# A change to a kernel

A Trainium2 kernel in Tile. Each change is traced through the code before it is run; then its result is given, and at the end why.

## The inputs

From the reference program:

~~~python
D_MODEL = 2048
BATCH = 1
SEQ = 256
DEPTH = 1
CHUNK = 64
D_MIX = D_MODEL
D_MLSTM = D_MIX // 2
MLSTM_HEADS = 4
MLSTM_HEAD_DIM = D_MLSTM // MLSTM_HEADS
D_RGLRU = D_MIX - D_MLSTM
RG_BLOCKS = 8
RG_BLOCK_DIM = D_RGLRU // RG_BLOCKS
CONV_WIDTH = 4
RG_C = 8.0
D_FF = 5632
FFN_WEIGHT = 0.5
ALPHA = float((2 * DEPTH) ** 0.25)
BETA = float((8 * DEPTH) ** -0.25)
LN_EPS = 1e-5
N_SUBLAYERS = 3
IN_COLS = 4 * D_MLSTM + 2 * MLSTM_HEADS + 2 * D_RGLRU
kernel_name = "hybrid_mlstm_rglru_macaron_block"
_drawn_inputs = setup_inputs
def setup_inputs(seed: int = 0) -> dict:
    key = jax.random.key(seed)
    ks = jax.random.split(key, 24)
    nrm = jax.random.normal
    f32 = jnp.float32
    x = nrm(ks[0], (BATCH, SEQ, D_MODEL), f32)
    c = nrm(ks[1], (BATCH, D_MODEL), f32)
    w_ada = nrm(ks[2], (DEPTH, D_MODEL, N_SUBLAYERS * 3 * D_MODEL), f32) * D_MODEL ** -0.5
    b_ada = 0.01 * nrm(ks[3], (DEPTH, N_SUBLAYERS * 3 * D_MODEL), f32)
    ffn1_w13 = nrm(ks[4], (DEPTH, D_MODEL, 2 * D_FF), f32) * D_MODEL ** -0.5
    ffn1_w2 = nrm(ks[5], (DEPTH, D_FF, D_MODEL), f32) * (D_FF ** -0.5 * BETA)
    w_in = nrm(ks[6], (DEPTH, D_MODEL, IN_COLS), f32) * D_MODEL ** -0.5
    f_start = 4 * D_MLSTM + MLSTM_HEADS
    b_in = 0.01 * nrm(ks[7], (DEPTH, IN_COLS), f32)
    b_in = b_in.at[:, f_start:f_start + MLSTM_HEADS].add(
        jnp.linspace(3.0, 6.0, MLSTM_HEADS, dtype=f32))
    mlstm_norm_g = 1.0 + 0.02 * nrm(ks[8], (DEPTH, MLSTM_HEADS, MLSTM_HEAD_DIM), f32)
    rg_conv_w = nrm(ks[9], (DEPTH, CONV_WIDTH, D_RGLRU), f32) * CONV_WIDTH ** -0.5
    rg_conv_b = 0.01 * nrm(ks[10], (DEPTH, D_RGLRU), f32)
    rg_wa = nrm(ks[11], (DEPTH, RG_BLOCKS, RG_BLOCK_DIM, RG_BLOCK_DIM), f32) * RG_BLOCK_DIM ** -0.5
    rg_ba = 0.01 * nrm(ks[12], (DEPTH, D_RGLRU), f32)
    rg_wx = nrm(ks[13], (DEPTH, RG_BLOCKS, RG_BLOCK_DIM, RG_BLOCK_DIM), f32) * RG_BLOCK_DIM ** -0.5
    rg_bx = 0.01 * nrm(ks[14], (DEPTH, D_RGLRU), f32)
    a_pow = jax.random.uniform(ks[15], (DEPTH, D_RGLRU), f32, 0.9, 0.999)
    p = a_pow ** (1.0 / RG_C)
    rg_lambda = jnp.log(p) - jnp.log1p(-p)
    w_out = nrm(ks[16], (DEPTH, D_MIX, D_MODEL), f32) * (D_MIX ** -0.5 * BETA)
    ffn2_w13 = nrm(ks[17], (DEPTH, D_MODEL, 2 * D_FF), f32) * D_MODEL ** -0.5
    ffn2_w2 = nrm(ks[18], (DEPTH, D_FF, D_MODEL), f32) * (D_FF ** -0.5 * BETA)
    ln_g = 1.0 + 0.02 * nrm(ks[19], (DEPTH, N_SUBLAYERS, D_MODEL), f32)
    ln_b = 0.01 * nrm(ks[20], (DEPTH, N_SUBLAYERS, D_MODEL), f32)
    return {"x": x, "c": c, "w_ada": w_ada, "b_ada": b_ada,
            "ffn1_w13": ffn1_w13, "ffn1_w2": ffn1_w2,
            "w_in": w_in, "b_in": b_in, "mlstm_norm_g": mlstm_norm_g,
            "rg_conv_w": rg_conv_w, "rg_conv_b": rg_conv_b,
            "rg_wa": rg_wa, "rg_ba": rg_ba, "rg_wx": rg_wx, "rg_bx": rg_bx,
            "rg_lambda": rg_lambda, "w_out": w_out,
            "ffn2_w13": ffn2_w13, "ffn2_w2": ffn2_w2,
            "ln_g": ln_g, "ln_b": ln_b}
def setup_inputs(seed=0):
    import zlib
    import numpy as np
    out = dict(_drawn_inputs(seed))
    spreads = {}
    factors = {'b_ada': 4.294,
     'mlstm_norm_g': 8.0,
     'rg_conv_b': 8.0,
     'rg_ba': 8.0,
     'rg_bx': 8.0,
     'ln_b': 2.912}
    for name, (base, spread) in spreads.items():
        noise = np.random.default_rng([zlib.crc32(name.encode()), seed]).standard_normal(out[name].shape)
        drawn = base * np.exp(spread * noise) if base else spread * noise
        out[name] = __import__('jax').numpy.asarray(drawn.astype(out[name].dtype))
    for name, factor in factors.items():
        out[name] = (out[name] * factor).astype(out[name].dtype)
    return out
~~~

## The kernel

This version passes the check below. Parts that the changes do not touch are left out, as marked.

~~~python
from contextlib import ExitStack, contextmanager
from itertools import chain
import numpy as np
import concourse.bass as bass
import concourse.tile as tile
from concourse import mybir
from concourse._compat import with_exitstack
from concourse.masks import make_identity
F32 = mybir.dt.float32
F32R = mybir.dt.float32r
AF = mybir.ActivationFunctionType
ALU = mybir.AluOpType
P = 128
D = 2048
S = 256
KT = D // P
NT = S // P
DFF = 5632
NFF = DFF // P
H = 4
DH = 256
CW = 4
RG_C = 8.0
ALPHA = float(2.0 ** 0.25)
EPS = 1e-5
GRP = 8
STAGES = (3, 4, 4, 5)
RAMP = 24
KEPT = 3
EARLY = ((0, 0), (0, 1), (1, 0), (1, 1))
# ... lines 31 to 38 stand in the diff
    cst = ctx.enter_context(tc.tile_pool(name="cst", bufs=1))
    big = ctx.enter_context(tc.tile_pool(name="big", bufs=1))
    wp = ctx.enter_context(tc.tile_pool(name="wp", bufs=1))
    psp = ctx.enter_context(tc.tile_pool(name="psp", bufs=8, space=bass.MemoryType.PSUM))
    sm = ctx.enter_context(tc.tile_pool(name="sm", bufs=4))
    ph = ctx.enter_context(tc.tile_pool(name="ph", bufs=1))
    def slot(name, dtype=F32):
        return ph.tile([P, SLOT], dtype, tag="slot", bufs=6, name=name)
    def spare():
        return [slot(w, F32R)[:, 0:2048] for w in ("sh", "sl")]
    def bank(name):
        return psp.tile([P, 512], F32, tag="ps", name=name)
    wide = [False]
    n_raw = [1]
    def raw_tile(name):
        n_raw[0] += wide[0]
        if wide[0] and n_raw[0] % 3 == 0:
            return slot(name)[:, 0:D]
# ... lines 57 to 65 stand in the diff
        raw, name, into = tile
        hi, lo = into() if into else [wp.tile([P, 2048], F32R, tag=w, bufs=3, name=w[0] + name) for w in ("hi", "lo")]
        step = 512 if fine[0] else 2048
        cols = [slice(c, c + step) for c in range(0, 2048, step)]
        for w in cols:
            act.copy(cut(hi, w), like(raw[:, w], hi))
        for w in cols:
            low.tensor_sub(cut(lo, w), like(raw[:, w], lo), cut(hi, w).bitcast(F32))
        return hi, lo
    def load_w(src, name, into=None):
        return split(load(src, name, into), nc.scalar, nc.vector)
    def cut(t, w):
        return t[:, w] if len(t.shape) == 2 else t[:, w.start // P:w.stop // P, :]
    def like(ap, t):
        return ap if len(t.shape) == 2 else ap.rearrange("p (a b) -> p a b", b=P)
    class Pinned:
        def __init__(self, engine):
            self.engine = engine
            self.last = None
        def __getattr__(self, op):
            def issue(*args, **kw):
                self.last = getattr(self.engine, op)(*args, **kw)
                tc.keep_in_program_order(self.last)
                return self.last
            return issue
    V, A, G, T, Q = (Pinned(e) for e in (nc.vector, nc.scalar, nc.gpsimd, nc.tensor, nc.sync))
# ... lines 92 to 94 left out
    def behind():
        with ExitStack() as stack:
            for e in (V, A, G):
                stack.enter_context(tc.issue_after(e.last.ins))
            yield
    ident = cst.tile([P, P], F32, name="ident")
    make_identity(nc, ident)
    mhalf = cst.tile([P, 1], F32, name="mhalf")
    nc.gpsimd.memset(mhalf, -0.5)
    def rows_of(ps, col):
        for k in range(4):
            T.matmul(ps[:, k * P:(k + 1) * P], col[:, k:k + 1].to_broadcast([P, P]), ident, start=True, stop=True)
# ... lines 107 to 113 stand in the diff
    c_rows = [bank(f"pc{n}") for n in range(4)]
# ... lines 115 to 128 stand in the diff
        raw = raw_tile(f"ada{i}") if raw is None else raw
        base = badac[:, s, j, kt:kt + 1]
        cs = [slice(n * D // parts, (n + 1) * D // parts) for n in range(parts)]
        for c in cs:
            queue().dma_start(raw[:, c], a["w_ada"][i][:, c])
        for n, c in enumerate(cs):
            to = adac[:, s, j, kt:kt + 1] if n == parts - 1 else sc[:, n:n + 1]
            vec.tensor_tensor_reduce(raw[:, c], raw[:, c], scb[:, c], 1.0, base, ALU.mult, ALU.add, to)
            base = to
    def ada_until(s, j, kt):
        while any(key == (s, j, kt) for _, key in todo):
            ada_tile(V if wide[0] else nc.vector)
    def tick():
        credit[0] += credit[1]
        while todo and credit[0] >= 1.0:
            credit[0] -= 1.0
            ada_tile(V if wide[0] else nc.vector)
    def gate_rows(s, weight):
        ps = bank(f"adag{s}")
        nc.tensor.transpose(ps[0:KT, 0:P], adac[:, s, 2, :], ident)
# ... lines 149 to 155 stand in the diff
        r = sm.tile([P, 1], F32, tag="rs", name="rs" + name)
        nc.gpsimd.tensor_tensor(r, v, mhalf, op=ALU.pow)
        return r
    def modulate(s, ns, k0, k, act=nc.scalar, vec=nc.vector, kept=None):
        for kt in range(k0, k0 + k, 2):
            w = min(2, k0 + k - kt)
            ps = bank(f"tu{s}_{kt}")
            for j in range(w):
                for t in range(NT):
                    nc.tensor.transpose(ps[:, j * S + t * P:j * S + (t + 1) * P],
                                        ns[t][:, (kt + j) * P:(kt + j + 1) * P], ident)
            u = sm.tile([P, 2, S], F32, tag="u", bufs=2, name=f"u{s}_{kt}")
            if kept is not None:
# ... lines 169 to 173 left out
            cast = act.copy(uh[:, kt:kt + w, :], u[:, 0:w, :])
            end = vec.tensor_sub(ul[:, kt:kt + w, :], u[:, 0:w, :], uh[:, kt:kt + w, :].bitcast(F32))
        return cast, end
    def ln_rows(s):
        gb = []
        for w in ("ln_g", "ln_b"):
            r = raw_tile(f"{w}{s}")
            nc.sync.dma_start(r, a[w][s:s + 1, :].to_broadcast([P, D]))
            gb.append(r)
        return gb
    def both(k):
        return u2[:, k].rearrange("p w b -> p (w b)")
    def stat_u(ps, hl):
        hi, lo = hl
        for k in range(KT):
# ... lines 189 to 203 stand in the diff
        tk = slice(t * P, (t + 1) * P)
        o = like(ps, hi)
        for j in range(4):
            w = slice(j * 512, (j + 1) * 512)
            T.matmul(o, uh[:, 4 * k + j, tk], cut(hi, w), start=first and j == 0, stop=False)
            T.matmul(o, uh[:, 4 * k + j, tk], cut(lo, w), start=False, stop=False)
        between()
        if both:
            mov_low(ps, hl, k, t, last)
    def mov_low(ps, hl, k, t, last=False):
        o = like(ps, hl[0])
# ... lines 215 to 223 stand in the diff
    def rows(k):
        return lambda: [u2[:, i:i + 4].rearrange("p a w b -> p (a w b)") for i in (k, k + 4)]
    def residual(s, t, n, y, sts, add=None):
        c = slice(n * 512, (n + 1) * 512)
        g = sm.tile([P, 512], F32, tag="gy", bufs=2, name=f"gy{s}{t}{n}")
        nc.vector.tensor_mul(g, y, gate[:, c])
        (add or (nc.gpsimd if sts else nc.vector)).tensor_add(x[:, t, c], x[:, t, c], g)
        if sts:
            nc.vector.bn_stats(sts[t][:, n, :], x[:, t, c])
    def scale_x():
        for t in range(NT):
            A.mul(x[:, t, :], x[:, t, :], ALPHA)
    def rstd_in_order(var, nm, sign=1.0):
        v = sm.tile([P, 1], F32, tag="ve", name="ve" + nm)
        G.tensor_scalar(v, var, sign, EPS, op0=ALU.mult, op1=ALU.add)
        r = sm.tile([P, 1], F32, tag="rs", name="rs" + nm)
        G.tensor_tensor(r, v, mhalf, op=ALU.pow)
        return r
    def boundary(s, ps, hls, order, mm, sts, following, gated=False):
        cs = [slice(c, c + 512) for c in range(0, D, 512)]
        ready = ()
        if following:
            tiles, nm, ready, in_slots, fill, has_time, turn_at = following
            fw = {k: load(tiles[k], f"{nm}{k}", spare if k in in_slots else None) for k in ready}
# ... lines 248 to 253 left out
        def products(t):
            for n in order[t]:
                if (t, n) not in ps:
                    ps[t, n] = bank(f"tl{s}{t}{n}")
                end = mm(ps[t, n], t, n)
            return end
        def take(t, n):
            gy = ps[t, n]
            if not gated:
                gy = sm.tile([P, 512], F32, tag="gy", bufs=2, name=f"gy{s}{t}{n}")
# ... lines 264 to 277 left out
                diag = sm.tile([P, 512], F32, tag="gy", bufs=2, name=f"dm{s}{t}")[:, 0:P]
# ... lines 279 to 291 left out
                    junk = sm.tile([P, 512], F32, tag="gy" if t else "u", bufs=2, name=f"junk{s}{t}{n}")
# ... lines 293 to 328 left out
        def u_high(t, u, k, on_vector=False):
            to = uh[:, 4 * k:4 * k + 4, t * P:(t + 1) * P]
# ... lines 331 to 334 left out
        def u_low(t, u, k):
            tk = slice(t * P, (t + 1) * P)
# ... lines 337 to 340 left out
            return [wp.tile([P, 2048], F32R, tag=w, bufs=3, name=w[0] + name) for w in ("hi", "lo")]
        def high(raw, hl, i0=0, i1=4):
# ... lines 343 to 356 left out
        mrb, sums, tots = {}, {}, {}
# ... lines 358 to 365 left out
        end = products(1)
# ... lines 367 to 383 left out
        hl = {**fw, **{k: place(f"{nm}{k}") for k in late}}
# ... lines 385 to 441 left out
        for i, (ps, raw, k, j, first, last) in enumerate(whole):
# ... lines 443 to 471 left out
        if two:
            high(raw_of[late[1]], hl[late[1]], 2, 4)
            low(raw_of[late[1]], hl[late[1]])
        u_low(1, us[3], 3)
        mov_u(ps1, hl[3], 3, 1, False, True)
# ... lines 477 to 482 left out
        fine[0] = False
        nxt.append(([ps0, ps1], nps, more_hl, raws))
    def met(passed, src, nm):
        _, ps, hl, raws = passed
        pss = [ps, bank(f"{nm}b1")]
        alone = [k for k in range(4) if k not in raws]
        for k in range(4):
            if k:
                hl = split((raws[k], f"{nm}b{k}", None), nc.scalar, nc.vector) if k in raws else load_w(src[k], f"{nm}b{k}")
            if k in alone:
                mov_t(pss[0], hl, uh, ul, k * 4, 0, not raws and k == 0, k == alone[-1])
            mov_t(pss[1], hl, uh, ul, k * 4, 1, k == 0, k == 3)
# ... lines 495 to 524 stand in the diff
                swiglu(b, t, pg[t], pv[t])
        def swiglu(b, t, g, v):
            sg = sm.tile([P, 512], F32, tag="u", bufs=2, name=f"sg{s}{b}{t}")
            nc.scalar.activation(sg, g, AF.Silu)
            nc.vector.tensor_mul(sg, sg, v)
            to_turn.append((b, t, sg))
        def turn_one(end):
            if not to_turn:
                return
            b, t, sg = to_turn.pop(0)
            hth, htl = hts[4 * b // GRP]
            i = 4 * b % GRP
            tk = slice(t * P, (t + 1) * P)
            ps = bank(f"th{b}{t}")
            with tc.issue_after(end.ins):
                for j in range(4):
                    nc.tensor.transpose(ps[:, j * P:(j + 1) * P], sg[:, j * P:(j + 1) * P], ident)
            ps = ps.rearrange("p (a b) -> p a b", a=4)
            nc.scalar.copy(hth[:, i:i + 4, tk], ps)
            nc.vector.tensor_sub(htl[:, i:i + 4, tk], ps, hth[:, i:i + 4, tk].bitcast(F32))
            if to_make:
                swiglu(*to_make.pop(0))
        room = [r[:, 512 * i:512 * (i + 1)] for r in (*yacc, gate, x[:, 0, :], x[:, 1, :]) for i in range(4)]
        part = {}
# ... lines 549 to 552 left out
        def ramp(ns):
# ... lines 554 to 556 left out
            ns, turned, spent, rest = ns()
            for st, k in enumerate(STAGES):
                credit[:] = 0.0, RAMP_RATE[st]
                first, last = st == 0, st == len(STAGES) - 1
# ... lines 561 to 564 left out
                hls = {} if first else {0: ahead}
# ... lines 566 to 576 left out
                def products(b, p, pss, j0, j1, pe=nc.tensor):
                    order = [(t, j) for t in range(NT) for j in range(j0, j1)]
                    for t, j in order if b or p else sorted(order, key=lambda tj: tj[1]):
                        tk = slice(t * P, (t + 1) * P)
                        i = (2 * b + p) * k + j
                        hi, lo = tile_of(i // 4)
                        w = slice(i % 4 * 512, (i % 4 + 1) * 512)
                        go = j == 0 and (first or b != KEPT)
                        end = j == k - 1 and (last or b != KEPT)
# ... lines 586 to 589 left out
                if first:
# ... lines 591 to 608 left out
                    def whole(b, p, j):
                        i = 2 * b + p
                        for t in range(NT):
                            end = T.matmul(held[b, p][t], us[j // 2][:, j % 2, t * P:(t + 1) * P],
# ... lines 613 to 623 left out
                    for kt, spot in ((1, free), (2, None)):
# ... lines 625 to 629 left out
                        for g in EARLY:
                            end = whole(*g, kt)
# ... lines 632 to 634 left out
                for b in range(RAMP // 4):
                    for p in range(2):
# ... lines 637 to 647 left out
                        if (b, p) in held:
                            pss = held[b, p]
                        else:
                            pss = banks(b, p)
                            with ExitStack() as stack:
                                for m in made if b < 2 else ():
                                    stack.enter_context(tc.issue_after(m.ins))
                                if st == 1 and (b, p) == (0, 0):
                                    for j in range(k):
                                        for t in range(NT):
                                            end = nc.tensor.matmul(
                                                pss[t], unsplit[j][:, t * P:(t + 1) * P],
                                                ahead[0][:, j * 512:(j + 1) * 512], start=j == 0, stop=j == k - 1)
                                else:
                                    end = products(b, p, pss, 0, k)
                                for i in range(k if first else 0, 0 if last else min(3 * k, ((2 * b + p + 3) * k + 3) // 4)):
                                    tile_of(i)
                        if b != KEPT:
                            for t in range(NT):
                                if first:
                                    A.copy(part[b, p][t], pss[t])
                                else:
                                    (nc.vector if last else V).tensor_add(part[b, p][t], part[b, p][t], pss[t])
                        if first and b < 2 and p:
                            tile_of(4 + b)
                        turn_one(end)
                    if last and b < 4:
                        g, v = (kept if b == KEPT else {p: part[b, p] for p in range(2)}).values()
                        for t in range(NT):
                            swiglu(b, t, g[t], v[t])
                n_w += 3 * k
# ... lines 679 to 685 stand in the diff
                    nc.scalar.dma_start(rgp, a["rgp"])
                to_make.extend((b, t, part[b, 0][t], part[b, 1][t]) for b in (4, 5) for t in range(NT))
# ... lines 688 to 700 stand in the diff
            nk = len(grp) // 4
            for n in range(4):
                c = slice(n * 512, (n + 1) * 512)
                pss = [bank(f"py{gi}_{n}_{t}") for t in range(NT)]
                for k in range(nk):
                    kg = grp[0] // 4 + k
                    end = mov_w(pss, load_w(w2[kg * 4 + n], f"w2{s}_{kg}_{n}"), hth, htl, k * 4,
                                k == 0, k == nk - 1)
                    if n or k:
                        turn_one(end)
                for t in range(NT):
                    if gi == 0:
                        evac.append(nc.scalar.copy(yacc[t][:, c], pss[t]))
                    else:
                        nc.vector.tensor_add(yacc[t][:, c], yacc[t][:, c], pss[t])
        ps_last = {}
        def g2_kept(gi):
            hth, htl = hts[gi]
            for t in range(NT):
                for n in range(4):
                    ps_last[t, n] = bank(f"tl{s}{t}{n}")
            for n in range(4):
                for k in range(2):
                    hl = load_w(w2[(2 * gi + k) * 4 + n], f"w2{s}_{2 * gi + k}_{n}")
                    for t in range(NT):
# ... lines 726 to 789 stand in the diff
        fine[0] = True
# ... lines 791 to 796 stand in the diff
        nc.vector.tensor_scalar_add(q, z, 2.0)
        nc.vector.reciprocal(q, q)
        nc.vector.tensor_mul(z, z, q)
        nc.vector.tensor_mul(q, z, z)
        nc.vector.tensor_scalar_mul(dst, q, 1.0 / 17)
        for k in (15, 13, 11, 9, 7, 5, 3):
            nc.vector.scalar_tensor_tensor(dst, dst, 1.0 / k, q, op0=ALU.add, op1=ALU.mult)
        nc.vector.scalar_tensor_tensor(dst, dst, 1.0, z, op0=ALU.add, op1=ALU.mult)
        nc.vector.tensor_scalar_mul(dst, dst, 2.0)
# ... lines 806 to 809 left out
    def softplus_lambda():
        lam = rgp[:, 7, :]
        log1p_exp_neg(sp8, lam, spt[:, 2, :], spt[:, 3, :])
        nc.vector.tensor_scalar(spt[:, 4, :], lam, -1.0, 0.0, op0=ALU.mult, op1=ALU.max)
# ... lines 814 to 816 left out
    def mixer(following):
# ... lines 818 to 824 left out
        def proj(i0, n, dst, after=None):
# ... lines 826 to 833 left out
            r = sm.tile([P, 512], F32, tag="gy", bufs=2, name=name)
            nc.scalar.dma_start(r, src[:, c].to_broadcast([P, 512]))
            return r
        for n in range(2):
            c = slice(n * 512, (n + 1) * 512)
            w = [a["w_vo"][8 + n * 4 + k] for k in range(4)]
            if n == 0:
                passed = nxt.pop()
                pss = passed[0]
                credit[:] = -2.0, MIX_RATE
                og = slot("og")[:, 0:2048].rearrange("p (t d) -> p t d", t=NT)
            else:
                pss = met(passed, w, "o1")
# ... lines 847 to 856 left out
        hl = wp.tile([P, 2048], F32R, tag="hi", bufs=3, name="hif").rearrange("p (a b) -> p a b", b=P)
# ... lines 858 to 861 left out
        ig, fg, lf, z4, q4 = [ggt[0:4, i * S:(i + 1) * S] for i in range(5)]
# ... lines 863 to 1011 left out
        sts = new_stats(s)
        pss = {}
# ... lines 1014 to 1046 left out
        fine[0] = True
        order = ((2, 3, 0, 1), (2, 0, 3, 1))
        hls = {k: load_w(a["w_out"][k * 4 + 3], f"wo3{k}", {1: rows(8), 3: spare}.get(k)) for k in order[0]}
        def last(ps, t, n):
            for i, k in enumerate(order[t]):
                ah, al = (uh, ul) if k < 2 else (rh, rl)
                mov_t(ps, hls[k], ah, al, k % 2 * 4, t, i == 0, i == 3)
        boundary(s, {}, hls, ((3,), (3,)), last, sts, following)
    def start():
# ... lines 1056 to 1068 left out
        for t in range(NT):
# ... lines 1070 to 1075 left out
            nb = sm.tile([P, 1], F32, tag="nb", name=f"nbx{t}")
            if t == 0:
                V.tensor_scalar_add(badac[:, :, 1, :], badac[:, :, 1, :], 1.0)
# ... lines 1079 to 1082 left out
            mom.append((r, nb))
            c = slice(0, STAGES[0] * P)
            A.activation(n0[t][:, c], x[:, t, c], AF.Identity, bias=nb, scale=r)
            for j in range(STAGES[0]):
                T.transpose(turned[j][:, t * P:(t + 1) * P], n0[t][:, j * P:(j + 1) * P], ident)
            if t == 0:
                silu_rows()
            idle(spent[1], (13, 10)[t])
        def rest():
            c = slice(STAGES[0] * P, D)
            for t in range(NT):
                r, nb = mom[t]
                A.activation(n0[t][:, c], x[:, t, c], AF.Identity, bias=nb, scale=r)
        return n0, turned, spent, rest
    nxt = []
# ... lines 1098 to 1104 stand in the diff
    out += [(2, j, kt) for kt in range(KT) for j in range(2)] + [(2, 2, kt) for kt in range(KT)]
    return out
def _cols(w):
    k, n = w.shape
    return np.ascontiguousarray(w.reshape(k // P, P, n // P, P).transpose(2, 1, 0, 3)).reshape(n // P, P, k)
def _rows(w):
    k, n = w.shape
    return np.ascontiguousarray(w.reshape(k // 512, 4, P, n // 512, 512).transpose(0, 3, 2, 1, 4)).reshape(
        k // 512, n // 512, P, 2048)
def _chan(v):
    return np.ascontiguousarray(v.reshape(-1, P).T)
def _layout(x, c, w_ada, b_ada, ffn1_w13, ffn1_w2, w_in, b_in, mlstm_norm_g, rg_conv_w, rg_conv_b, rg_wa, rg_ba,
# ... lines 1117 to 1120 left out
    w = w_ada[0].reshape(D, 3, 3, KT, P).transpose(1, 2, 3, 4, 0)
    o["w_ada"] = np.stack([w[t] for t in _ada_tiles()])
    o["b_ada"] = _chan(b_ada[0])
    for i, (w13, w2) in enumerate(((ffn1_w13, ffn1_w2), (ffn2_w13, ffn2_w2)), 1):
        o[f"w13_{i}"] = np.concatenate([
            _rows(np.ascontiguousarray(w13[0][:, c + v:c + v + 512])).reshape(-1, P, 2048)
# ... lines 1127 to 1129 left out
    k0, tiles = 0, []
# ... lines 1131 to 1171 left out
~~~

## The check

Each version is built for the chip and then run in the instruction-level simulator with its race detector on. The run must end, and the outputs must be finite and agree with the reference within bounds. A version can fail by a data race, a semaphore race, a deadlock, NaN or inf, wrong values, a read of memory that it has not written, or a refusal by the build. The simulator fills memory that was never written with NaN and refuses most reads of bytes that still belong to an earlier tile. Tile gives a tile its slot at its first write; tiles of one tag take their slots in the order in which the code first writes them, while other ready work may be reordered; a deadlock over slots is found when the kernel is built.

## Change 1, to the kernel above

~~~diff
--- before.py
+++ after.py
@@ -31,8 +31,18 @@
 RAMP_RATE = (1.0, 0.8, 1.0, 0.6)
 FFN1_RATE = 0.88
 MIX_RATE = 0.5
-FFN2_RATE = 0.3
+FFN2_RATE = (0.8, 0.3)
 SLOT = 2176
+DOUBLE = ()
+BY_DMA = ()
+class Held:
+    def __init__(self, tile):
+        self.tile = tile
+    def __getitem__(self, key):
+        if isinstance(self.tile, list):
+            p, t, c = key
+            return self.tile[t][p, c]
+        return self.tile[key]
 @with_exitstack
 def block_kernel(ctx: ExitStack, tc: tile.TileContext, a: dict, out: bass.AP):
     nc = tc.nc
@@ -57,9 +67,9 @@
         return wp.tile([P, 2048], F32, tag="raw", bufs=4, name=name)
     credit = [0.0, 0.0]
     fine = [False]
-    def load(src, name, into=None):
+    def load(src, name, into=None, raw=None):
         tick()
-        raw = raw_tile("r" + name)
+        raw = raw or raw_tile("r" + name)
         queue().dma_start(raw, src)
         return raw, name, into
     def split(tile, act, low):
@@ -107,7 +117,9 @@
     def idle(ps, n):
         for _ in range(n):
             T.matmul(ps[:, 0:P], ident, ident, start=True, stop=True)
-    scb = big.tile([P, D], F32, name="scb")
+    def row_tile(name):
+        return big.tile([P, D], F32, tag="row", bufs=2, name=name)
+    scb = row_tile("scb")
     sc = cst.tile([P, KT], F32, name="sc")
     nc.scalar.dma_start(sc, a["c"])
     nc.scalar.activation(sc, sc, AF.Silu)
@@ -115,14 +127,18 @@
     idle(c_rows[3], 9)
     for n in range(4):
         rows_of(c_rows[n], sc[:, 4 * n:4 * n + 4])
-    x = big.tile([P, NT, D], F32, name="x")
+    def tokens(name):
+        return big.tile([P, NT, D], F32, tag="x", name=name)
+    x = Held(tokens("x0"))
     u2 = big.tile([P, KT, 2, S], F32R, name="u2")
     uh, ul = u2[:, :, 0, :], u2[:, :, 1, :]
     badac = cst.tile([P, 3, 3, KT], F32, name="badac")
     adac = cst.tile([P, 3, 3, KT], F32, name="adac")
     modc = adac[:, :, 0:2, :]
-    gate = big.tile([P, D], F32, name="gate")
-    rowd = ctx.enter_context(tc.tile_pool(name="dr", bufs=1, space=bass.MemoryType.DRAM)).tile([KT, P], F32, name="rowd")
+    gate = Held(row_tile("gate0"))
+    dr = ctx.enter_context(tc.tile_pool(name="dr", bufs=1, space=bass.MemoryType.DRAM))
+    rowd = dr.tile([KT, P], F32, name="rowd")
+    xd = dr.tile([P, NT, D], F32, name="xd")
     todo = list(enumerate(_ada_tiles()))
     def ada_tile(vec=nc.vector, parts=1, raw=None):
         i, (s, j, kt) = todo.pop(0)
@@ -149,7 +165,9 @@
         row = sm.tile([KT, P], F32, tag="grow", bufs=1, name=f"grow{s}")
         nc.scalar.mul(row, ps[0:KT, 0:P], weight)
         nc.gpsimd.dma_start(rowd, row)
-        nc.gpsimd.dma_start(gate, rowd.rearrange("a b -> (a b)").rearrange("(o n) -> o n", o=1).to_broadcast([P, D]))
+        if s == 2:
+            gate.tile = row_tile("gate2")
+        nc.gpsimd.dma_start(gate[:, :], rowd.rearrange("a b -> (a b)").rearrange("(o n) -> o n", o=1).to_broadcast([P, D]))
     def rstd_of(var, name):
         v = sm.tile([P, 1], F32, tag="ve", name="ve" + name)
         nc.gpsimd.tensor_scalar_add(v, var, EPS)
@@ -189,15 +207,15 @@
             nc.tensor.matmul(ps, hi[:, k * P:(k + 1) * P], both(k), start=k == 0, stop=False)
         for k in range(KT):
             nc.tensor.matmul(ps[:, 0:S], lo[:, k * P:(k + 1) * P], uh[:, k, :], start=False, stop=k == KT - 1)
-    def mov_t(ps, hl, acth, actl, k0, t, first, last):
+    def mov_t(ps, hl, acth, actl, k0, t, first, last, pe=nc.tensor, **kw):
         hi, lo = hl
         tk = slice(t * P, (t + 1) * P)
         for j in range(4):
             w = slice(j * 512, (j + 1) * 512)
             o = like(ps, hi)
-            nc.tensor.matmul(o, acth[:, k0 + j, tk], cut(hi, w), start=first and j == 0, stop=False)
-            nc.tensor.matmul(o, acth[:, k0 + j, tk], cut(lo, w), start=False, stop=False)
-            end = nc.tensor.matmul(o, actl[:, k0 + j, tk], cut(hi, w), start=False, stop=last and j == 3)
+            pe.matmul(o, acth[:, k0 + j, tk], cut(hi, w), start=first and j == 0, stop=False, **kw)
+            pe.matmul(o, acth[:, k0 + j, tk], cut(lo, w), start=False, stop=False, **kw)
+            end = pe.matmul(o, actl[:, k0 + j, tk], cut(hi, w), start=False, stop=last and j == 3, **kw)
         return end
     def mov_u(ps, hl, k, t, first, last, between=lambda: None, both=True):
         hi, lo = hl
@@ -215,9 +233,9 @@
         for j in range(4):
             w = slice(j * 512, (j + 1) * 512)
             T.matmul(o, ul[:, 4 * k + j, t * P:(t + 1) * P], cut(hl[0], w), start=False, stop=last and j == 3)
-    def mov_w(pss, hl, acth, actl, k0, first, last):
+    def mov_w(pss, hl, acth, actl, k0, first, last, pe=nc.tensor):
         for t in range(NT):
-            end = mov_t(pss[t], hl, acth, actl, k0, t, first, last)
+            end = mov_t(pss[t], hl, acth, actl, k0, t, first, last, pe)
         return end
     def half(t):
         return lambda: [u[:, :, t * P:(t + 1) * P] for u in (uh, ul)]
@@ -495,30 +513,27 @@
         return pss
     def new_stats(s):
         return [sm.tile([P, 4, 6], F32, tag="sts", bufs=2, name=f"sts{s}{t}") for t in range(NT)]
-    def ffn(s, w13, w2, start, following=None):
+    def ffn(s, w13, w2, start, following):
         yacc = [slot(f"yacc{t}")[:, 0:D] for t in range(NT)]
         groups = [list(range(g, min(g + GRP, NFF))) for g in range(0, NFF, GRP)]
         hts = {}
         to_turn = []
         to_make = []
         evac = []
-        b0 = RAMP // 4 if start else 0
+        b0 = RAMP // 4
         sts = new_stats(s)
         def new_h(gi):
             hts[gi] = [slot(f"{w}{gi}", F32R)[:, 0:GRP * S].rearrange("p (a b) -> p a b", a=GRP) for w in ("hth", "htl")]
-        def rows_block(b, passed=None):
+        def rows_block(b):
             i = 8 * (b - b0)
-            if passed:
-                pg, pv = passed[0], met(passed, w13[4:8], f"fv{s}")
-            else:
-                pg = [bank(f"fg{s}{b}{t}") for t in range(NT)]
-                for k in range(4):
-                    end = mov_w(pg, load_w(w13[i + k], f"fg{s}_{b}{k}"), uh, ul, k * 4, k == 0, k == 3)
-                    if k in (1, 2):
-                        turn_one(end)
-                pv = [bank(f"fv{s}{b}{t}") for t in range(NT)]
-                for k in range(4):
-                    mov_w(pv, load_w(w13[i + 4 + k], f"fv{s}_{b}{k}"), uh, ul, k * 4, k == 0, k == 3)
+            pg = [bank(f"fg{s}{b}{t}") for t in range(NT)]
+            for k in range(4):
+                end = mov_w(pg, load_w(w13[i + k], f"fg{s}_{b}{k}"), uh, ul, k * 4, k == 0, k == 3)
+                if k in (1, 2):
+                    turn_one(end)
+            pv = [bank(f"fv{s}{b}{t}") for t in range(NT)]
+            for k in range(4):
+                mov_w(pv, load_w(w13[i + 4 + k], f"fv{s}_{b}{k}"), uh, ul, k * 4, k == 0, k == 3)
             if 4 * b // GRP not in hts:
                 new_h(4 * b // GRP)
             for t in range(NT):
@@ -679,7 +694,7 @@
                 k0 += k
         def g1(gi):
             grp = groups[gi]
-            if start and gi == 2:
+            if gi == 2:
                 new_h(gi)
                 with tc.issue_after(evac[-1].ins):
                     nc.scalar.dma_start(bq, a["b_s"])
@@ -688,13 +703,12 @@
                 for t in range(NT):
                     swiglu(*to_make.pop(0))
                 return
-            if start and gi == 3:
+            if gi == 3:
                 for t in range(NT):
                     nc.scalar.dma_start(x[:, t, :], a["x"][t * P:(t + 1) * P, :])
                 scale_x()
             for b in range(grp[0] // 4, grp[-1] // 4 + 1):
-                if b or start:
-                    rows_block(b)
+                rows_block(b)
         def g2(gi):
             grp = groups[gi]
             hth, htl = hts[gi]
@@ -726,64 +740,23 @@
                         end = mov_t(ps_last[t, n], hl, hth, htl, k * 4, t, k == 0, False)
                     if n or k:
                         turn_one(end)
-        def closing(gi):
-            kgs = [(kg, hts[kg // 2], kg % 2 * 4) for kg in (2 * gi - 2, 2 * gi - 1, 2 * gi)]
-            pss, hls = {}, {}
-            def gated(k, into=None):
-                tile = load(w2[kgs[k][0] * 4 + 3], f"w2{s}l{k}", into)
-                for c in range(0, D, 512):
-                    nc.vector.tensor_mul(tile[0][:, c:c + 512], tile[0][:, c:c + 512], gate[:, 1536:])
-                hls[k] = split(tile, nc.scalar, nc.vector)
-            for i, (n, k) in enumerate(((0, 0), (0, 1), (1, 0), (0, 2), (1, 1), (1, 2), (2, 0), (2, 1), (2, 2))):
-                kg, h, k0 = kgs[k]
-                if not k:
-                    pss[n] = [bank(f"tl{s}{t}{n}") for t in range(NT)]
-                end = mov_w(pss[n], load_w(w2[kg * 4 + n], f"w2{s}_{kg}_{n}"), *h, k0, not k, k == 2)
-                if i:
-                    turn_one(end)
-                if i in (2, 5):
-                    gated(i // 2, half(i // 5))
-                if k == 2:
-                    for t in range(NT):
-                        residual(s, t, n, pss[n][t], sts, nc.vector)
-            credit[:] = 0.0, 0.0
-            fine[0] = True
-            gated(0)
-            def last(ps, t, n):
-                for i, (_, h, k0) in enumerate(kgs):
-                    end = mov_t(ps, hls[i], *h, k0, t, i == 0, i == 2)
-                return end
-            boundary(s, {}, hls, ((3,), (3,)), last, sts, None, True)
-        done = 0
-        if start is not None:
-            ramp(start)
-            credit[:] = 0.0, FFN1_RATE
-            done = 2
-            g2(0)
-        else:
-            credit[:] = -2.0, FFN2_RATE
-            rows_block(0, nxt.pop())
-        for gi in range(done, len(groups)):
+        ramp(start)
+        credit[:] = 0.0, FFN1_RATE
+        g2(0)
+        for gi in range(2, len(groups)):
             g1(gi)
-            if gi == 2 and not start:
-                scale_x()
             if gi == len(groups) - 2:
                 ada_until(s, 2, KT - 1)
                 gate_rows(s, 0.5)
                 credit[0] -= 2.0
-            if gi == len(groups) - 1 and following:
-                credit[:] = 0.0, 0.0
+            if gi == len(groups) - 1:
                 g2_kept(gi - 1)
-            elif gi == len(groups) - 1:
-                closing(gi)
-            elif gi:
+            else:
                 g2(gi - 1)
                 if gi == len(groups) - 2:
                     for t in range(NT):
                         for n in range(4):
                             residual(s, t, n, yacc[t][:, n * 512:(n + 1) * 512], None)
-        if not following:
-            return
         ada_until(s + 1, 1, KT - 1)
         hth, htl = hts[len(groups) - 1]
         credit[:] = 0.0, 0.0
@@ -791,6 +764,248 @@
         hls = [load_w(w2[(NFF // 4 - 1) * 4 + n], f"w2{s}l{n}", (spare, half(0), half(1), None)[n]) for n in range(4)]
         boundary(s, ps_last, hls, ((0, 1, 2, 3), (3, 0, 1, 2)),
                  lambda ps, t, n: mov_t(ps, hls[n], hth, htl, 0, t, False, True), sts, following)
+    def last_ffn(s, w13, w2):
+        n_b = NFF // 4
+        yacc = [slot(f"yacc{t}")[:, 0:D] for t in range(NT)]
+        sts = new_stats(s)
+        hts, to_turn = {}, []
+        def swiglu(b, t, g, v):
+            sg = sm.tile([P, 512], F32, tag="u", bufs=2, name=f"sg{s}{b}{t}")
+            nc.scalar.activation(sg, g, AF.Silu)
+            nc.vector.tensor_mul(sg, sg, v)
+            to_turn.append((b, t, sg))
+        def turn_one(end):
+            if not to_turn:
+                return
+            b, t, sg = to_turn.pop(0)
+            if b not in hts:
+                h = slot(f"ht{b}", F32R)[:, 0:2048].rearrange("p (w a b) -> p w a b", w=2, a=4)
+                hts[b] = h[:, 0], h[:, 1]
+            hth, htl = hts[b]
+            tk = slice(t * P, (t + 1) * P)
+            ps = bank(f"th{b}{t}")
+            with tc.issue_after(end.ins):
+                for j in range(4):
+                    nc.tensor.transpose(ps[:, j * P:(j + 1) * P], sg[:, j * P:(j + 1) * P], ident)
+            ps = ps.rearrange("p (a b) -> p a b", a=4)
+            nc.scalar.copy(hth[:, :, tk], ps)
+            nc.vector.tensor_sub(htl[:, :, tk], ps, hth[:, :, tk].bitcast(F32))
+        def rows_block(b, passed=None):
+            i = 8 * b
+            if passed:
+                pg, pv = passed[0], met(passed, w13[4:8], f"fv{s}")
+            else:
+                pg = [bank(f"fg{s}{b}{t}") for t in range(NT)]
+                for k in range(4):
+                    end = mov_w(pg, load_w(w13[i + k], f"fg{s}_{b}{k}"), uh, ul, k * 4, k == 0, k == 3)
+                    if k in (1, 2):
+                        turn_one(end)
+                pv = [bank(f"fv{s}{b}{t}") for t in range(NT)]
+                for k in range(4):
+                    mov_w(pv, load_w(w13[i + 4 + k], f"fv{s}_{b}{k}"), uh, ul, k * 4, k == 0, k == 3)
+            for t in range(NT):
+                swiglu(b, t, pg[t], pv[t])
+        def sums(q, to):
+            f = raw_tile(f"sums{q}").rearrange("p (a b) -> p a b", b=P)
+            for t in range(NT):
+                tk, k = slice(t * P, (t + 1) * P), slice(8 * q, 8 * q + 8)
+                nc.vector.tensor_add(f[:, 8 * t:8 * t + 8, :], uh[:, k, tk].bitcast(F32), ul[:, k, tk].bitcast(F32))
+            a11, a12, a21, a22 = (f[:, 4 * i:4 * i + 4, :] for i in range(4))
+            nc.vector.tensor_sub(a22, a21, a22)
+            nc.vector.tensor_sub(a21, a21, a11)
+            nc.vector.tensor_sub(a11, a22, a11)
+            nc.vector.tensor_add(a12, a12, a11)
+            hi, lo = to()
+            nc.scalar.copy(hi, f)
+            nc.vector.tensor_sub(lo, f, hi.bitcast(F32))
+            return hi, lo
+        def in_x():
+            both = big.tile([P, 2, KT, P], F32R, tag="x", name="ws0")
+            return both[:, 0], both[:, 1]
+        def in_slot():
+            return [t.rearrange("p (a b) -> p a b", b=P) for t in (
+                slot("ws1", F32R)[:, 0:2048], big.tile([P, D], F32R, tag="row", bufs=2, name="ws1l"))]
+        def yx_tile(kgs, n, k, pss, first, last):
+            hth, htl = hts[kgs[k]]
+            return mov_w(pss, load_w(w2[kgs[k] * 4 + n], f"w2{s}_{kgs[k]}_{n}"), hth, htl, 0, first, last, T)
+        def x_tiles(kgs, ns):
+            for n in ns:
+                pss = [bank(f"py{kgs[0]}_{n}_{t}") for t in range(NT)]
+                for k in range(2):
+                    yield yx_tile(kgs, n, k, pss, not k, k == 1)
+                c = slice(n * 512, (n + 1) * 512)
+                for t in range(NT):
+                    if kgs[0] == 0:
+                        nc.scalar.copy(yacc[t][:, c], pss[t])
+                    else:
+                        nc.vector.tensor_add(yacc[t][:, c], yacc[t][:, c], pss[t])
+        def fast_block(b, ws, xs, plan):
+            i = 8 * b
+            quads = len(ws)
+            dma = b in BY_DMA
+            W, vec = {}, nc.vector
+            f, ps = {}, {}
+            done = {}
+            def part(bk, hl, h, k0, t, first, last, again=False):
+                return mov_t(bk, hl, *h, k0, t, first, last, T, skip_group_check=again)
+            def fresh(q, k, row=False):
+                n = f"fw{s}_{b}{2 * q + k}"
+                return load(w13[i + 2 * q + k], n, None, row_tile(n) if row else None)
+            def halves(tile, w=""):
+                return split((tile[0], tile[1] + w, None), nc.scalar, nc.vector)
+            def seen(key, tag, bk, q):
+                if q == 0:
+                    f[key] = sm.tile([P, 512], F32, tag=tag, bufs=2, name=f"f{key}{s}{b}")
+                    nc.scalar.copy(f[key], bk)
+                else:
+                    vec.tensor_add(f[key], f[key], bk)
+            def at(key):
+                if key not in ps:
+                    ps[key] = bank(f"f{key}{b}")
+                return ps[key]
+            n_at, count = {}, {}
+            single = quads == 1
+            uses = {"2": quads + 2 * single, "4": quads + 2 * single, "5": quads, "3": quads}
+            def normal(key, hl, h, k0, t):
+                n_at[key] = n_at.get(key, 0) + 1
+                return part(at(key), hl, h, k0, t, n_at[key] == 1, n_at[key] == uses[key])
+            u = uh, ul
+            vs = []
+            for w in plan:
+                q = done.get(w, 0)
+                done[w] = q + 1
+                ku = 8 * q
+                if w == "P1":
+                    W["a", q] = fresh(q, 0, q == 0)
+                    if q:
+                        del ps["1"]
+                    end = part(at("1"), halves(W["a", q]), u, ku, 0, True, True)
+                    seen("1", "u", at("1"), q)
+                elif w == "P5":
+                    W["c", q] = fresh(q, 4, single and b >= 4)
+                    a, c = W["a", q], W["c", q]
+                    vec.tensor_sub(a[0], c[0], a[0])
+                    hl = halves(a, "p")
+                    if dma:
+                        nc.gpsimd.dma_start(c[0], w13[i + 2 * q + 5], accum_op=ALU.add)
+                    normal("5", hl, ws[q], 12, 0)
+                    if q == quads - 1:
+                        f["5"] = sm.tile([P, 512], F32, tag="gy", bufs=2, name=f"f5{s}{b}")
+                        nc.scalar.copy(f["5"], at("5"))
+                elif w == "P6":
+                    d = W["d", q] = fresh(q, 5, q == 1)
+                    vec.scalar_tensor_tensor(a[0], a[0], -1.0, d[0], op0=ALU.mult, op1=ALU.subtract)
+                    hl = halves(a, "q")
+                    if dma:
+                        nc.gpsimd.dma_start(a[0], w13[i + 2 * q + 1], accum_op=ALU.add)
+                    part(at("1"), hl, ws[q], 0, 0, False, True, True)
+                    seen("2", "gy", at("1"), q)
+                elif w == "P3":
+                    if single:
+                        part(at("5"), halves(d), ws[q], 4, 0, False, False, True)
+                    else:
+                        normal("3", halves(d), ws[q], 4, 0)
+                        if q:
+                            vec.tensor_add(f["2"], f["2"], f["5"])
+                            vec.tensor_add(f["2"], f["2"], at("3"))
+                elif w == "P7":
+                    c = W["c", q]
+                    if not dma:
+                        vec.tensor_add(c[0], c[0], d[0])
+                    part(at("1"), halves(c, "q"), ws[q], 8, 0, False, True, True)
+                    seen("3", "u", at("1"), q)
+                    if q:
+                        vec.tensor_add(f["5"], f["5"], f["3"])
+                elif w == "P2":
+                    W["b", q] = fresh(q, 1)
+                    normal("2", halves(W["b", q]), u, ku + 4, 0)
+                elif w == "P4":
+                    if not dma:
+                        vec.tensor_add(a[0], a[0], W["b", q][0])
+                    normal("4", halves(a, "r"), u, ku + 4, 1)
+                elif w == "G":
+                    hl = load_w(w13[i + 2 + q], f"fw{s}_{b}{2 + q}")
+                    for t in range(NT):
+                        normal("24"[t], hl, u, 8 + 4 * q, t)
+                elif w == "V":
+                    vs = [load_w(w13[i + 6 + k], f"fw{s}_{b}{6 + k}") for k in range(2)]
+                    for t in range(NT):
+                        for k in range(2):
+                            part(at("51"[t]), vs[k], u, 8 + 4 * k, t, False, k == 1, True)
+                    vec.tensor_add(f["2"], f["2"], at("5"))
+                    vec.tensor_add(f["5"], f["5"], at("1"))
+                elif w == "X":
+                    end = next(xs)
+                elif w == "t":
+                    turn_one(end)
+                for key, to in (("2", "1"), ("4", "3")):
+                    if n_at.get(key) == uses[key] and key not in count and to in f and done.get("P7", 0) == quads:
+                        count[key] = 1
+                        vec.tensor_add(f[to], f[to], at(key))
+                        nc.scalar.activation(f[to], f[to], AF.Silu)
+            for _ in xs:
+                assert False
+            for t, (h, v) in enumerate((("1", "2"), ("3", "5"))):
+                vec.tensor_mul(f[h], f[h], f[v])
+                to_turn.append((b, t, f[h]))
+        credit[:] = 0.0, FFN2_RATE[0]
+        rows_block(0, nxt.pop())
+        scale_x()
+        nc.gpsimd.dma_start(xd, x.tile)
+        rows_block(1)
+        credit[1] = FFN2_RATE[1]
+        ws = [sums(0, in_x)]
+        S4 = "P1 t X t P5 X P6 P3 X P7 P2 G P4 G X V".split()
+        S2 = "P1 t G t P5 X P6 P3 G P7 P2 X P4 V".split()
+        D6 = "P1 t X t P5 X P6 P3 X P7 P2 P4 P1 X P5 X P6 P3 X P7 P2 P4".split()
+        for b in range(2, n_b - 1, 2):
+            kgs = (b - 2, b - 1)
+            if b == 4:
+                ada_until(s, 2, KT - 1)
+                if DOUBLE:
+                    ws.append(sums(1, in_slot))
+            if b in DOUBLE:
+                fast_block(b, ws, x_tiles(kgs, (0, 1, 2)), D6)
+                fast_block(b + 1, ws[:1], x_tiles(kgs, (3,)), S2)
+            else:
+                fast_block(b, ws[:1], x_tiles(kgs, (0, 1)), S4)
+                fast_block(b + 1, ws[:1], x_tiles(kgs, (2, 3)), S4)
+        gate_rows(s, 0.5)
+        for t in range(NT):
+            for n in range(4):
+                c = slice(n * 512, (n + 1) * 512)
+                nc.vector.tensor_mul(yacc[t][:, c], yacc[t][:, c], gate[:, c])
+            nc.gpsimd.dma_start(yacc[t], xd[:, t, :], accum_op=ALU.add)
+        x.tile = yacc
+        pss, hls = {}, {}
+        kgs = tuple(range(n_b - 3, n_b))
+        def begun():
+            pss[0] = [bank(f"tl{s}{t}0") for t in range(NT)]
+            for k in range(2):
+                yield yx_tile(kgs, 0, k, pss[0], not k, False)
+        fast_block(n_b - 1, ws[:1], begun(), S2)
+        def gated(k, into=None):
+            tile = load(w2[kgs[k] * 4 + 3], f"w2{s}l{k}", into)
+            for c in range(0, D, 512):
+                nc.vector.tensor_mul(tile[0][:, c:c + 512], tile[0][:, c:c + 512], gate[:, 1536:])
+            hls[k] = split(tile, nc.scalar, nc.vector)
+        for i, (n, k) in enumerate(((1, 0), (1, 1), (0, 2), (1, 2), (2, 0), (2, 1), (2, 2))):
+            if not k:
+                pss[n] = [bank(f"tl{s}{t}{n}") for t in range(NT)]
+            end = mov_w(pss[n], load_w(w2[kgs[k] * 4 + n], f"w2{s}_{kgs[k]}_{n}"), *hts[kgs[k]], 0, not k, k == 2)
+            turn_one(end)
+            if i in (0, 3):
+                gated(1 + i // 3, half(i // 3))
+            if k == 2:
+                for t in range(NT):
+                    residual(s, t, n, pss[n][t], sts, nc.vector)
+        fine[0] = True
+        gated(0)
+        def last(ps, t, n):
+            for i in range(3):
+                end = mov_t(ps, hls[i], *hts[kgs[i]], 0, t, i == 0, i == 2)
+            return end
+        boundary(s, {}, hls, ((3,), (3,)), last, sts, None, True)
     def log1p_exp_neg(dst, src, z, q):
         nc.vector.scalar_tensor_tensor(z, src, -1.0, src, op0=ALU.mult, op1=ALU.max)
         nc.scalar.activation(z, z, AF.Exp, scale=-1.0)
@@ -1098,7 +1313,7 @@
     ffn(0, a["w13_1"], a["w2_1"], start, (a["w_vo"][8:16], "o", (0, 2, 1), (2,), (2, 3), False, 10))
     softplus_lambda()
     mixer((a["w13_2"][0:8], "f", (0, 1), (1,), (), True, 6))
-    ffn(2, a["w13_2"], a["w2_2"], None)
+    last_ffn(2, a["w13_2"], a["w2_2"])
 def _ada_tiles():
     out = [(0, j, kt) for kt in range(KT) for j in range(2)] + [(0, 2, kt) for kt in range(KT)]
     out += [(1, j, kt) for kt in range(KT) for j in range(2)] + [(1, 2, kt) for kt in range(KT)]
~~~

### Trace

1. Hunks, in order.
- Constants: `FFN2_RATE` becomes a pair; `DOUBLE = ()`, `BY_DMA = ()`; class `Held` wraps a tile or a list.
- `load` takes an optional `raw`.
- `scb` moves to `row_tile`: pool `big`, tag `row`, bufs=2, [128, 2048] F32.
- `x` becomes `Held(tokens("x0"))`, tag `x`, one buffer; `gate` becomes `Held(row_tile("gate0"))`; DRAM tile `xd` is new.
- `gate_rows(2)` takes a new `row_tile("gate2")`.
- `mov_t` takes an engine and keywords, `mov_w` an engine.
- `ffn` loses its no-start branches and `closing`.
- `last_ffn` is new: two plain blocks, eight seven-product blocks, then block 10; tags `slot`, `ps`, `raw`, `hi`, `lo`, `u`, `gy`, `row`, `x`.
- The last call becomes `last_ffn`.

2. Is space kept? `scb` and `gate` were 8 KiB per partition each, and `row` is 2 x 8 KiB. `x` was 2*2048*4 = 16 KiB, and `ws0` in tag `x` is 2*16*128*4 = 16 KiB. `xd` is in DRAM. SBUF does not grow through these.

3. `x` handoff. `scale_x()` scales x0 in place, `nc.gpsimd.dma_start(xd, x.tile)` copies it out, then `sums(0, in_x)` writes `ws0` into the one `x` slot. Tile makes that write wait for the accessors of x0, so the copy to DRAM comes first. Later `yacc[t]` is multiplied by gate and `nc.gpsimd.dma_start(yacc[t], xd[:, t, :], accum_op=ALU.add)` adds x back. The Trainium skill allows accumulation only from GpSimd, which this is. `x.tile = yacc` is a list, and `x[:, t, c]` maps to `yacc[t][:, c]`.

4. Is the algebra right? `n_b` = 44/4 = 11. `sums` gives, in order, A21-A22-A11, A12+A21-A22-A11, A21-A11, A21-A22 at indices 0, 4, 8, 12.
- P1: bank 1 = A11B11, copied to f1.
- P5: a = B12-B11; bank 5 = (A21-A22)(B12-B11), copied to f5.
- P6: a = B11-B12-B22; bank 1 gains (A21-A22-A11)a, copied to f2.
- P3: bank 5 gains (A12+A21-A22-A11)B22.
- P7: bank 1 gains (A21-A11)(B12+B22), copied to f3 = A21B11-A22B11+A22B12+A22B22.
- P4: a gains B21; A22a in bank 4 makes f3 = A21B11+A22B21.
- f2 + bank 5 = A11B12+A12B22; f5 + bank 1 = A21B12+A22B22; f1 + bank 2 = A11B11+A12B21.
The four outputs match. `G` loads gate tiles 2 and 3, `V` loads value tiles 6 and 7, and each is multiplied with both token halves. Banks 2 and 4 get three products, equal to `uses`.

5. Generator counts: S4 has four `X`, and `x_tiles` over two n yields four; the resume at `for _ in xs` only evacuates. S2 has two `X`, `begun` yields two. The assert does not fire.

6. `hts` order and the `slot` tag. At b=2, `t` turns (1,0) before the first X (hts[0]), and (1,1) before the second (hts[1]). At b=4 the live tiles are two yacc, plus hts 0, 1, 2 and 3 at most, which is six, the bufs. At b=10, hts[9] is complete after the second `t`; X then reads hts[8], hts[9]. hts[10] is turned at i=0 and i=1 and read at i=2. These line up.

7. Accumulators `f`. Tag `u` (bufs 2) holds f1 and f3, and `gy` holds f2 and f5. The next block's f1 copy needs the old f1 to be transposed; that transpose waits only for P1's last matmul, not for the copy. No loop there.

8. PSUM. Banks 1, 5, 2, 4 plus an X pair plus a turning bank fit in eight; an X pair is evacuated before the next pair is named. The later continuations set start False in the same bank, and each bank is its own tile, so no other `first_mm` clears its bits.

9. Tag `row`, two slots, in first-write order: scb, gate0, then one or two tiles per fast block. P1 asks `fresh(q, 0, q == 0)`, always a row tile at q=0. P5 asks `fresh(q, 4, single and b >= 4)`. At b=2 and 3, only `a` is a row tile. It may take gate0's slot after the mixer's residuals, while scb still serves the ada tiles. At b=4, `ada_until(s, 2, KT - 1)` has emptied `todo`, so scb is done; `a` and `c` take both slots. b=5 to b=9 repeat that, each waiting for P4 and P7 of the block before. No cycle to this point.

10. What follows b=9? `gate_rows(s, 0.5)` runs `gate.tile = row_tile("gate2")` and writes it, taking one of the two slots. gate2 is read at once by the yacc multiplies, and again after block 10: `gated` reads `gate[:, 1536:]`, and `residual` reads `gate[:, c]`. Its slot is therefore held past block 10.

11. Block 10 by hand: `fast_block(n_b - 1, ws[:1], begun(), S2)` has `quads` = 1, so `single` is True. P1: `fresh(0, 0, True)` takes the second slot. P5: `fresh(0, 4, single and b >= 4)` with 10 >= 4 is True, so `c` is a third row tile. Can a slot come free for it?
- `a` is still needed by `vec.tensor_sub(a[0], c[0], a[0])`, which reads `c`, and then by P6 and P4. Its release waits for c.
- gate2 is released after the last residual, which needs hts[10], made from block 10's f2 and f5, which need c.
So c's DMA waits for a or gate2, and both wait for c.

12. Can reordering help? Tiles of one tag are first written in code order: gate2, a10, c10. Neither gate2's later readers nor a10's can move ahead of c10. The scheduler has no slot to give on any schedule.

13. Remaining: `raw` (bufs 4) holds c and d, then b, beside short-lived loads (X, G, V or an ada tile) at b=2 and 3, and drains. The lines of `boundary` and of the mixer that are left out are not needed for the finding.

14. Weighing: the algebra, the x handoff and the PSUM use hold. The one fault is certain and does not depend on timing: three live tiles (gate2, a, c) in a tag with two buffers at block 10. The forecast is that the build finds a slot deadlock.

Verdict before the run: it deadlocks (chance of passing: 4 in 100).

### Result

The version deadlocked.

~~~text
DeadlockException: Deadlock detected!
Tile fw2_104_12301 (needed by I-12302, InstDMACopy from kernel.py::73) is waiting for a slot of tag 'row' of pool 'big' (bufs=2); all of that tag's slots are held by fw2_100_12233, gate2_12221.
Tile rw22_9_0_12461 (needed by I-12462, InstDMACopy from kernel.py::73) is waiting for a slot of tag 'raw' of pool 'wp' (bufs=4); all of that tag's slots are held by rfw2_101_12441, rfw2_103_12392, rfw2_105_12355, rw22_8_0_12325.
If the tiles on a line above must be live at the same time, raise bufs= for their tag or give some of them another tag.
  line 1383, in kernel: with tile.TileContext(nc, schedule_with_timeline_sim=True) as tc:
~~~

## Trying a fix

Steps 10 and 11 found this fault: `fw2_100` is block 10's `a`, `gate2` holds the other `row` slot, and `fw2_104` is `c`. The `raw` line, where `rw22_9_0` waits, follows from the stall. A repair must keep `c` out of `row` there; `raw` already serves blocks 2 and 3. Single blocks after `ws1l` under `DOUBLE` share the slip while `ws1l` is still to be read.

~~~diff
--- before.py
+++ after.py
@@ -883,5 +883,5 @@
                     seen("1", "u", at("1"), q)
                 elif w == "P5":
-                    W["c", q] = fresh(q, 4, single and b >= 4)
+                    W["c", q] = fresh(q, 4, single and 4 <= b < n_b - 1 and not DOUBLE)
                     a, c = W["a", q], W["c", q]
                     vec.tensor_sub(a[0], c[0], a[0])
~~~

At block 10 only gate2 and `a` now want `row`, which has two slots. `c` takes one of four `raw` slots: in code order `c`, `d` and one G or X load are live, three at most, until P7 frees `c` and `d`. The arithmetic and the SBUF total stay as they are. What the deadlock may have hidden is the closing boundary, or a race or wrong value that only the simulator run can show. Chance of passing: 80 in 100.

The patched version passed the check.

The pass confirms that with `c` in `raw` at block 10 the slots suffice, and the values agree with the reference; the patched version was not run on a chip. The patch cures the fault for the check and gives up only the `row` buffer for that one `c`. The part `not DOUBLE` was not exercised, since `DOUBLE = ()`, and concerns only its single blocks. The word "must" before the patch was too strong: keeping `a` out of `row` at block 10 would also leave two live tiles there, though that was not run. A third `row` buffer would remove the wait as well, but its 8 KiB per partition would not fit. The printed tags `slot`, `raw`, `hi`, `lo`, `row`, `x`, `u` and `gy`, with `u2`, already take 203 KiB, and the Trainium skill's page on SBUF gives about 208 KiB per partition as usable.

## Why change 1 failed

A tile waits for a free slot of its tag, and a slot comes free only after the last use of the tile in it. The rule comes from the message and the settled rules of the check. Before the change, `gate` and `scb` were tiles of `big` with no shared tag, and the weight tiles of the closing feed-forward were loaded by `load` through `raw_tile`, so no weight tile competed with the gate for a slot.

On a chip. The build stops while the instructions are being ordered, so no program exists and nothing reaches a chip.

The trace in hindsight. The forecast was right, and by the right cause. Step 11 decided it.

One detail there is incomplete: "gate2 is released after the last residual". `gated(0)` follows that loop in the code and reads `gate[:, 1536:]` once more, so release waits for that read too; the cycle stands.

The recount of the products, `X` yields (four for S4, two for S2) and `uses` holds. Step 13 looked at `raw` for blocks 2 and 3 alone and did not foresee the second line of the message. The pass of the patched version bears out the algebra, the `x` handoff, PSUM and the `hts` slots as far as the check reaches. No second fault showed.

To carry over. When several kinds of tile are moved into one tag with few buffers, count the tiles live together at each special trip, above all the last, including a tile allocated just before it and read after it.
